# A change to a kernel

A Trainium2 kernel in Tile. Each change is traced through the code before it is run; then its result is given, and at the end why.

## The inputs

From the reference program:

~~~python
D_MODEL = 1024
BATCH = 1
SEQ = 1024
DEPTH = 2
N_MEM = 256
XA_HEADS = 4
XA_HEAD_DIM = D_MODEL // XA_HEADS
GM_CHUNK = 128
GM_INNER = D_MODEL
GM_GROUPS = 8
GM_GROUP_DIM = GM_INNER // GM_GROUPS
RW_HEAD_DIM = 64
RW_HEADS = D_MODEL // RW_HEAD_DIM
RW_DECAY_LORA = max(32, int(round(1.8 * D_MODEL ** 0.5 / 32)) * 32)
RW_AAA_LORA = max(32, int(round(1.8 * D_MODEL ** 0.5 / 32)) * 32)
RW_MV_LORA = max(32, int(round(1.3 * D_MODEL ** 0.5 / 32)) * 32)
RW_GATE_LORA = max(32, int(round(0.6 * D_MODEL ** 0.8 / 32)) * 32)
RW_GN_EPS = 64e-5
NORM_EPS = 1e-12
D_FF = -(-8 * D_MODEL // (3 * 256)) * 256
RMS_EPS = 1e-6
LN_EPS = 1e-5
kernel_name = "gmlp_rwkv7_interleaved_memxattn_sandwich"
_first_inputs = setup_inputs
_narrow_inputs = setup_inputs
~~~

The reference program's inputs, by name, type and shape:

~~~text
x: float32 [1, 1024, 1024]
mem: float32 [1, 256, 1024]
norm_gains: float32 [2, 6, 1024]
mem_norm_gains: float32 [2, 1024]
xa_wq: float32 [2, 1024, 1024]
xa_wkv: float32 [2, 1024, 2048]
xa_wo: float32 [2, 1024, 1024]
ffn_w_in: float32 [2, 1024, 5632]
ffn_w_out: float32 [2, 2816, 1024]
gm_w_in: float32 [1, 1024, 2048]
gm_b_in: float32 [1, 2048]
gm_ln_g: float32 [1, 1024]
gm_ln_b: float32 [1, 1024]
gm_w_s: float32 [1, 8, 128, 128]
gm_b_s: float32 [1, 8, 128]
gm_w_out: float32 [1, 1024, 1024]
rw_mix: float32 [1, 6, 1024]
rw_w_rkv: float32 [1, 3, 1024, 1024]
rw_w0: float32 [1, 1024]
rw_w1: float32 [1, 1024, 64]
rw_w2: float32 [1, 64, 1024]
rw_a0: float32 [1, 1024]
rw_a1: float32 [1, 1024, 64]
rw_a2: float32 [1, 64, 1024]
rw_g1: float32 [1, 1024, 160]
rw_g2: float32 [1, 160, 1024]
rw_k_k: float32 [1, 1024]
rw_k_a: float32 [1, 1024]
rw_r_k: float32 [1, 16, 64]
rw_ln_g: float32 [1, 1024]
rw_ln_b: float32 [1, 1024]
rw_w_o: float32 [1, 1024, 1024]
rw_v0: float32 [0, 1024]
rw_v1: float32 [0, 1024, 32]
rw_v2: float32 [0, 32, 1024]
~~~

## The kernel

This version passes the check below. Parts that the changes do not touch are left out, as marked.

~~~python
from contextlib import ExitStack
import concourse.bass as bass
import concourse.tile as tile
from concourse import mybir
from concourse.masks import make_identity
F32 = mybir.dt.float32
F32R = mybir.dt.float32r
BF16 = mybir.dt.bfloat16
AF = mybir.ActivationFunctionType
ALU = mybir.AluOpType
AX = mybir.AxisListType
PSUM = bass.MemoryType.PSUM
P = 128
S = 1024
D = 1024
KD = D // P
NT = S // P
D_FF = 2816
RMS_EPS = 1e-6
LN_EPS = 1e-5
class Trunk:
    def __init__(self, tc, ctx, I):
        self.tc, self.nc, self.I = tc, tc.nc, I
        nc = self.nc
        ep = ctx.enter_context
        self.const = ep(tc.tile_pool(name="const", bufs=1))
        self.sm = ep(tc.tile_pool(name="sm", bufs=20))
        self.ps = ep(tc.tile_pool(name="ps", bufs=8, space=PSUM))
        self.A = ep(tc.tile_pool(name="A", bufs=32))
        self.ident = self.const.tile([P, P], F32, name="ident")
        make_identity(nc, self.ident)
        self.junk = self.const.tile([P, 512], BF16, name="junk")
# ... lines 33 to 36 left out
    def open_main(self, wr, wp, t4):
        self.main = ExitStack()
        ep = self.main.enter_context
        self.wr = ep(self.tc.tile_pool(name="wr", bufs=wr))
        self.wp = ep(self.tc.tile_pool(name="wp", bufs=wp))
        self.t4 = ep(self.tc.tile_pool(name="t4", bufs=t4))
        self.gb = ep(self.tc.tile_pool(name="gb", bufs=2))
    def close_main(self):
        self.main.close()
    def later(self, task):
        self.tasks.append(task)
    def tick(self, n=1):
        for _ in range(n):
            if self.tasks:
                try:
                    next(self.tasks[0])
                except StopIteration:
                    self.tasks.pop(0)
    def drain(self):
        while self.tasks:
            self.tick()
    def x(self, half):
        while half not in self.xT:
            assert self.tasks
            self.tick()
        return self.xT[half]
    def order(self, n, lead):
        return [(m, 0) for m in range(lead)] + [(m, 1) for m in range(lead)] + [(m, h) for m in range(lead, n) for h in range(2)]
    def a32(self):
        return self.A.tile([P, D], F32, name="a", tag="a")
    def a32r(self):
        return self.A.tile([P, D], F32R, name="a", tag="a")
    def bank(self):
        return self.ps.tile([P, 512], F32, name="ps", tag="ps")
    def small(self, n=1):
        return self.sm.tile([P, n], F32, name="sm", tag="sm")
    def tmp(self):
        return self.t4.tile([P, D], F32, name="t4", tag="t4")
    def dram(self, shape, dtype=F32):
        self.ndram += 1
        return self.tc.dram_tile(shape, dtype, name=f"scr{self.ndram}")
    def split(self, hi, lo, src):
        self.nc.scalar.copy(hi, src)
        self.nc.vector.tensor_sub(lo, src, hi)
    def wsplit(self, dma_pairs):
        nc = self.nc
        raw = self.wr.tile([P, D], F32, name="wr", tag="wr")
        for dst, src in dma_pairs(raw):
            nc.sync.dma_start(dst, src)
        hi = self.wp.tile([P, D], F32R, name="wh", tag="wh")
        lo = self.wp.tile([P, D], F32R, name="wl", tag="wl")
        self.split(hi, lo, raw)
        return hi, lo
    def wcols(self, w, c0):
        def f(raw):
            return [(raw.rearrange("p (k c) -> p k c", k=KD),
                     w[:, c0:c0 + P].rearrange("(k p) c -> p k c", p=P))]
        hi, lo = self.wsplit(f)
        return hi.rearrange("p (k c) -> p k c", k=KD), lo.rearrange("p (k c) -> p k c", k=KD)
    def wrows(self, w, r0, c0=0):
        return self.wsplit(lambda raw: [(raw, w[r0:r0 + P, c0:c0 + D])])
    def mm3(self, out, ah, al, bh, bl, start, stop):
        nc = self.nc
        nc.tensor.matmul(out, lhsT=ah, rhs=bh, start=start, stop=False)
        nc.tensor.matmul(out, lhsT=ah, rhs=bl, start=False, stop=False)
        nc.tensor.matmul(out, lhsT=al, rhs=bh, start=False, stop=stop)
    def wrows2(self, w, r0, c0):
        def f(raw):
            return [(raw.rearrange("p (k c) -> p k c", k=2),
                     w[r0:r0 + 2 * P, c0:c0 + 512].rearrange("(k p) c -> p k c", p=P))]
        hi, lo = self.wsplit(f)
        return hi.rearrange("p (k c) -> p k c", k=2), lo.rearrange("p (k c) -> p k c", k=2)
    def proj_cols(self, w, xT, n=512, rate=1):
        ps = self.bank()
        wh, wl = w
        xh, xl = xT
        for k in range(KD):
            self.mm3(ps[:, :n], wh[:, k, :], wl[:, k, :], xh[k], xl[k], k == 0, k == KD - 1)
            if k % 4 == 3:
                self.tick(rate)
        return ps
    def rows_pass(self, xT, half, w, c0, evac, rate=1):
        xh, xl = xT
        for c in range(2):
            banks = [self.bank() for _ in range(4)]
            for kk in range(KD // 2):
                wh, wl = self.wrows2(w, kk * 2 * P, c0 + c * 512)
                for k2 in range(2):
                    k = 2 * kk + k2
                    for t in range(4):
                        ts_ = slice(t * P, (t + 1) * P)
                        self.mm3(banks[t], xh[k][:, ts_], xl[k][:, ts_], wh[:, k2, :], wl[:, k2, :], k == 0, k == KD - 1)
                    self.tick(rate)
            for t in range(4):
                evac(c, half * 4 + t, banks[t])
    def chunks(self):
        out = []
        for _ in range(2):
            tl = [self.a32r() for _ in range(KD // 2)]
            out.append([tl[k // 2][:, (k % 2) * 512:(k % 2) * 512 + 512] for k in range(KD)])
        return out
    def rstd(self, ss, scale, eps):
        nc = self.nc
        n = ss.shape[1]
        v = self.small(n)
        nc.vector.tensor_scalar(v, ss, scale, eps, op0=ALU.mult, op1=ALU.add)
        s = self.small(n)
        nc.scalar.activation(s, v, AF.Sqrt)
# ... lines 145 to 147 left out
        nc.vector.tensor_mul(t, r, r)
        nc.vector.tensor_mul(t, t, v)
        nc.vector.tensor_scalar(t, t, -0.5, 1.5, op0=ALU.mult, op1=ALU.add)
        o = self.small(n)
        nc.vector.tensor_mul(o, r, t)
        return o
    def gain_bc(self, row):
        g = self.gb.tile([P, D], F32, name="gb", tag="gb")
        self.nc.sync.dma_start(g, row.partition_broadcast(P))
        return g
    def sumsq(self, ss, src):
        for c in range(2):
            self.nc.scalar.activation(self.junk, src[:, c * 512:c * 512 + 512], AF.Square, accum_out=ss[:, c:c + 1])
    def sums(self, n):
        s = self.small(2 * n)
        return s, s.rearrange("p (c n) -> p c n", c=2)
    def rstd2(self, s, n, scale, eps):
        self.nc.vector.tensor_add(s[:, 0:n], s[:, 0:n], s[:, n:2 * n])
        return self.rstd(s[:, 0:n], scale, eps)
    def turn(self, half, xs):
        nc = self.nc
        if self.fp32_in:
            if not self.hF:
                self.hF = [self.a32() for _ in range(KD)]
            out = self.hF
        else:
            out = self.chunks()
        for k in range(KD):
            ps = self.bank()
            for t in (3, 2, 1, 0):
                nc.tensor.transpose(ps[:, t * P:(t + 1) * P], xs[t][:, k * P:(k + 1) * P], self.ident)
            if self.fp32_in:
                nc.scalar.copy(out[k][:, half * 512:half * 512 + 512], ps)
            else:
                self.split(out[0][k], out[1][k], ps)
            yield
        self.xT[half] = out
    def start(self, x, g):
        self.xT = {}
        def task(half):
            nc = self.nc
            xs = []
            s, s3 = self.sums(4)
            for i in range(4):
                t = half * 4 + i
                a = self.a32()
                nc.sync.dma_start(a, x[t * P:(t + 1) * P, :])
                xs.append(a)
            yield
            for i in range(4):
                self.sumsq(s3[:, :, i], xs[i])
            yield
            r = self.rstd2(s, 4, 1.0 / D, RMS_EPS)
            for i in range(4):
                nc.vector.scalar_tensor_tensor(out=xs[i], in0=xs[i], scalar=r[:, i:i + 1], in1=g, op0=ALU.mult, op1=ALU.mult)
            yield
            yield from self.turn(half, xs)
        for half in range(2):
            self.later(task(half))
    def closer(self, gpost_row, xin, xout, gpre_row):
        nc = self.nc
        gpost = self.gain_bc(gpost_row)
        gpre = None if gpre_row is None else self.gain_bc(gpre_row)
        self.xT, self.hF = {}, []
        fp32_in = self.fp32_in
        def close(tiles, hs, s):
            n = len(tiles)
            xr = []
            for t in tiles:
                xr.append(self.tmp())
                nc.sync.dma_start(xr[-1], xin[t * P:(t + 1) * P, :])
            yield
            r = self.rstd2(s, n, 1.0 / D, RMS_EPS)
            yield
            s, s3 = self.sums(n)
            for i, t in enumerate(tiles):
                nc.vector.scalar_tensor_tensor(out=xr[i], in0=hs[i], scalar=r[:, i:i + 1], in1=xr[i], op0=ALU.mult, op1=ALU.add)
                nc.sync.dma_start(xout[t * P:(t + 1) * P, :], xr[i])
                if gpre is not None:
                    self.sumsq(s3[:, :, i], xr[i])
                yield
            if gpre is None:
                return
            r = self.rstd2(s, n, 1.0 / D, RMS_EPS)
            yield
            for i in range(n):
                nc.vector.scalar_tensor_tensor(out=hs[i], in0=xr[i], scalar=r[:, i:i + 1], in1=gpre, op0=ALU.mult, op1=ALU.mult)
            yield
            self.fp32_in = fp32_in
            yield from self.turn(tiles[0] // 4, hs)
        close.gpost, close.follow = gpost, gpre is not None
        return close
    def out_rows(self, xT, w, close, rate=1):
        nc = self.nc
        for half in range(2):
            hs = []
            s, s3 = self.sums(4)
            def evac(c, t, ps):
                i = t % 4
                if c == 0:
                    hs.append(self.a32())
                cs = slice(c * 512, c * 512 + 512)
                nc.scalar.activation(self.junk, ps, AF.Square, accum_out=s3[:, c:c + 1, i])
                nc.vector.tensor_mul(hs[i][:, cs], ps, close.gpost[:, cs])
            self.rows_pass(xT(half), half, w, 0, evac, rate)
            self.later(close(range(half * 4, half * 4 + 4), hs, s))
    def ffn(self, w_in, w_out, mk_close):
        nc = self.nc
        y = None
        sizes = [2] * 9 + [4]
        m0 = 0
        for gi, size in enumerate(sizes):
            first, last = gi == 0, gi == len(sizes) - 1
            group, ws, hf = [], [], []
            for m, half in self.order(size, size if first else 0):
                if half == 0:
                    ws.append((self.wcols(w_in, (m0 + m) * P), self.wcols(w_in, D_FF + (m0 + m) * P)))
                    hf.append(self.tmp())
                    group.append((self.a32r(), self.a32r()))
                sl = slice(half * 512, half * 512 + 512)
                pg = self.proj_cols(ws[m][0], self.x(half))
                pu = self.proj_cols(ws[m][1], self.x(half))
                h = hf[m][:, sl]
                nc.scalar.activation(h, pg, AF.Silu)
                nc.vector.tensor_mul(h, h, pu)
                if first:
                    self.split(group[m][0][:, sl], group[m][1][:, sl], h)
                elif half == 1:
                    self.split(*group[m], hf[m])
            group = [(hh, hl, self.wrows(w_out, (m0 + m) * P)) for m, (hh, hl) in enumerate(group)]
            m0 += size
            if first:
                y = [self.a32() for _ in range(NT)]
            if last:
                close = mk_close()
                n = 4 if close.follow else 1
            for t in range(NT):
                ts_ = slice(t * P, (t + 1) * P)
                if last and t % n == 0:
                    s, s3 = self.sums(n)
                for c in range(2):
                    cs = slice(c * 512, c * 512 + 512)
                    ps = self.bank()
                    for i, (hh, hl, (wh, wl)) in enumerate(group):
                        self.mm3(ps, hh[:, ts_], hl[:, ts_], wh[:, cs], wl[:, cs], i == 0, i == size - 1)
                    if first:
                        nc.vector.tensor_copy(y[t][:, cs], ps)
                    else:
                        nc.vector.tensor_add(y[t][:, cs], ps, y[t][:, cs])
                    if last:
                        nc.scalar.activation(self.junk, y[t][:, cs], AF.Square, accum_out=s3[:, c:c + 1, t % n])
                        nc.vector.tensor_mul(y[t][:, cs], y[t][:, cs], close.gpost[:, cs])
                    self.tick()
                if last and t % n == n - 1:
                    self.later(close(range(t - n + 1, t + 1), y[t - n + 1:t + 1], s))
    def params(self, parts):
        nc = self.nc
        n = sum(a.shape[0] for a in parts)
        rows = self.tmp()
        at = 0
        for a in parts:
            nc.sync.dma_start(rows[at:at + a.shape[0], 0:P], a)
            at += a.shape[0]
        ps = self.bank()
        nc.tensor.transpose(ps[:, :n], rows[:n, 0:P], self.ident[:n, :n])
        out = self.const.tile([P, n], F32, name="pcol")
        nc.vector.tensor_copy(out, ps[:, :n])
        return out
    def gmlp(self, w_in, b_in, ln_b, w_s, b_s, w_out, bu, lng, mk_close):
        nc = self.nc
        ws = self.tmp()
        wsv = ws.rearrange("t (g s) -> t g s", g=KD)
        nc.sync.dma_start(wsv, w_s.rearrange("g t s -> t g s"))
        nc.gpsimd.affine_select(out=wsv, in_=wsv, pattern=[[0, KD], [-1, P]], base=0, channel_multiplier=1,
                                compare_op=ALU.is_ge, fill=0.0)
        wt = self.tmp()
        wth, wtl = self.a32r(), self.a32r()
        for j in range(2):
            ps = self.bank()
            for i in range(4):
                g = 4 * j + i
                nc.tensor.transpose(ps[:, i * P:(i + 1) * P], ws[:, g * P:(g + 1) * P], self.ident)
            js = slice(j * 512, j * 512 + 512)
            nc.vector.tensor_copy(wt[:, js], ps)
            self.split(wth[:, js], wtl[:, js], wt[:, js])
        q = self.a32()
        lb = self.gain_bc(ln_b)
        bs = self.gain_bc(b_s.rearrange("g t -> (g t)"))
        for j in range(2):
            ps = self.bank()
            for i in range(4):
                gs = slice((4 * j + i) * P, (4 * j + i + 1) * P)
                nc.tensor.matmul(ps[:, i * P:(i + 1) * P], lhsT=lb[:, gs], rhs=wt[:, gs], start=True, stop=True)
            js = slice(j * 512, j * 512 + 512)
            nc.vector.tensor_add(q[:, js], ps, bs[:, js])
        bv = self.gain_bc(b_in[D:])
        mixed = [self.a32() for _ in range(KD)]
        def gate(half, vs):
            s = self.small(4)
            for i in range(4):
                nc.scalar.activation(vs[i], vs[i], AF.Gelu, accum_out=s[:, i:i + 1])
                yield
            nm = self.small(4)
            nc.vector.tensor_scalar_mul(nm, s, -1.0 / D)
            ss, ss3 = self.sums(4)
            for i in range(4):
                for c in range(2):
                    nc.scalar.activation(self.junk, vs[i][:, c * 512:c * 512 + 512], AF.Square, bias=nm[:, i:i + 1],
                                         accum_out=ss3[:, c:c + 1, i])
            yield
            r = self.rstd2(ss, 4, 1.0 / D, LN_EPS)
            yield
            for i in range(4):
                nc.vector.tensor_scalar(vs[i], vs[i], nm[:, i:i + 1], r[:, i:i + 1], op0=ALU.add, op1=ALU.mult)
                vh, vl = self.a32r(), self.a32r()
                self.split(vh, vl, vs[i])
                yield
                ts_ = slice((half * 4 + i) * P, (half * 4 + i + 1) * P)
                for j in range(2):
                    pm = self.bank()
                    for g4 in range(4):
                        gs = slice((4 * j + g4) * P, (4 * j + g4 + 1) * P)
                        self.mm3(pm[:, g4 * P:(g4 + 1) * P], vh[:, gs], vl[:, gs], wth[:, gs], wtl[:, gs], True, True)
                    for g4 in range(4):
                        g = 4 * j + g4
                        nc.vector.scalar_tensor_tensor(out=mixed[g][:, ts_], in0=pm[:, g4 * P:(g4 + 1) * P], scalar=lng[:, g:g + 1],
                                                       in1=q[:, g * P:(g + 1) * P], op0=ALU.mult, op1=ALU.add)
                    yield
        for half in range(2):
            vs = []
            def evac(c, t, ps):
                cs = slice(c * 512, c * 512 + 512)
                if c == 0:
                    vs.append(self.tmp())
                nc.vector.tensor_add(vs[t % 4][:, cs], ps, bv[:, cs])
            self.rows_pass(self.x(half), half, w_in, D, evac)
            self.later(gate(half, vs))
        prod = [self.chunks(), self.chunks()]
        ws = []
        for m, half in self.order(KD, 4):
            if half == 0:
                ws.append(self.wcols(w_in, m * P))
            elif m == 0:
                self.drain()
            ps = self.proj_cols(ws[m], self.x(half))
            nc.scalar.activation(ps, ps, AF.Gelu, bias=bu[:, m:m + 1])
            f = mixed[m][:, half * 512:half * 512 + 512]
            nc.vector.tensor_mul(f, f, ps)
            if half == 1:
                for i in range(2):
                    self.split(prod[i][0][m], prod[i][1][m], mixed[m][:, i * 512:i * 512 + 512])
        self.out_rows(lambda half: prod[half], w_out, mk_close())
    def mem_kv(self, mem, g_row, wkv):
        nc = self.nc
        gm = self.a32()
        nc.sync.dma_start(gm, g_row.partition_broadcast(P))
        ms = []
        s, s3 = self.sums(2)
        for t in range(2):
            a = self.a32()
            nc.sync.dma_start(a, mem[t * P:(t + 1) * P, :])
            self.sumsq(s3[:, :, t], a)
            ms.append(a)
        r = self.rstd2(s, 2, 1.0 / D, RMS_EPS)
        for t in range(2):
            nc.vector.scalar_tensor_tensor(out=ms[t], in0=ms[t], scalar=r[:, t:t + 1], in1=gm, op0=ALU.mult, op1=ALU.mult)
        mh = [self.a32r() for _ in range(2)]
        ml = [self.a32r() for _ in range(2)]
        for j in range(4):
            ps = self.bank()
            for i in range(2):
                k = 2 * j + i
                for t in range(2):
                    nc.tensor.transpose(ps[:, i * 256 + t * P:i * 256 + (t + 1) * P], ms[t][:, k * P:(k + 1) * P], self.ident)
            js = slice((j % 2) * 512, (j % 2) * 512 + 512)
            self.split(mh[j // 2][:, js], ml[j // 2][:, js], ps)
        mk = lambda tl, k: tl[k // 4][:, (k % 4) * 256:(k % 4) * 256 + 256]
        kv = self.dram([4, P, 2, 1024])
        for h in range(4):
            kt = self.t4.tile([P, 2, 512], F32R, name="t4", tag="t4")
            for dt in range(2):
                ps = self.proj_cols(self.wcols(wkv, (2 * h + dt) * P), [[mk(x, k) for k in range(KD)] for x in (mh, ml)], 256)
                ds = slice(dt * 256, dt * 256 + 256)
                self.split(kt[:, 0, ds], kt[:, 1, ds], ps[:, :256])
            nc.gpsimd.dma_start(kv[h, :, :, 0:512], kt)
        banks = [[self.bank() for _ in range(2)] for _ in range(2)]
        for k in range(KD):
            wh, wl = self.wrows(wkv, k * P, D)
            for mt in range(2):
                a = slice(mt * P, (mt + 1) * P)
                for c in range(2):
                    cs = slice(c * 512, c * 512 + 512)
                    self.mm3(banks[mt][c], mk(mh, k)[:, a], mk(ml, k)[:, a], wh[:, cs], wl[:, cs], k == 0, k == KD - 1)
            self.tick()
        for mt in range(2):
            vt = [self.t4.tile([P, 4, 256], F32R, name="t4", tag="t4") for _ in range(2)]
            for c in range(2):
                self.split(*[v[:, 2 * c:2 * c + 2, :].rearrange("p h d -> p (h d)") for v in vt], banks[mt][c])
            for i in range(2):
                nc.gpsimd.dma_start(kv[:, :, i, 512 + mt * 256:512 + mt * 256 + 256].rearrange("h p d -> p h d"), vt[i])
        return kv
    def xattn(self, kv, wq, wo, mk_close):
        nc = self.nc
        q, ws = [], []
        for m, half in self.order(KD, 4):
            if half == 0:
                ws.append(self.wcols(wq, m * P))
                q.append(self.a32())
            ps = self.proj_cols(ws[m], self.x(half))
            nc.scalar.copy(q[m][:, half * 512:half * 512 + 512], ps)
        self.drain()
        oc = [[[], []], [[], []]]
        scale = 1.0 / 16.0
        def load(half, h):
            kvh, kvl = self.a32r(), self.a32r()
            nc.gpsimd.dma_start(kvh, kv[h, :, 0])
            nc.gpsimd.dma_start(kvl, kv[h, :, 1])
            qh, ql = self.a32r(), self.a32r()
            for dt in range(2):
                ds = slice(dt * 512, dt * 512 + 512)
                self.split(qh[:, ds], ql[:, ds], q[2 * h + dt][:, half * 512:half * 512 + 512])
            return {"kv": (kvh, kvl), "q": (qh, ql)}
        def scores(T, tp):
            kvh, kvl = T["kv"]
            qh, ql = T["q"]
            if tp == 0:
                T["p"] = self.tmp()
            ps = self.bank()
            for i in range(2):
                for dt in range(2):
                    ts_ = slice(dt * 512 + (tp * 2 + i) * P, dt * 512 + (tp * 2 + i + 1) * P)
                    ms = slice(dt * 256, dt * 256 + 256)
                    self.mm3(ps[:, i * 256:i * 256 + 256], qh[:, ts_], ql[:, ts_], kvh[:, ms], kvl[:, ms], dt == 0, dt == 1)
            mx, nm, sm, rs = [self.small(2) for _ in range(4)]
            nc.vector.tensor_reduce(mx, ps.rearrange("p (i m) -> p i m", i=2), axis=AX.X, op=ALU.max)
# ... lines 483 to 490 left out
        def turn(T, tp):
            if tp == 0:
                T["pt"] = [self.a32r().rearrange("p (m t) -> p m t", m=2) for _ in range(2)]
            p = T["p"][:, tp * 512:tp * 512 + 512]
            pt = self.bank()
            for mc in range(2):
                for i in range(2):
                    nc.tensor.transpose(pt[:, mc * 256 + i * P:mc * 256 + (i + 1) * P],
                                        p[:, i * 256 + mc * P:i * 256 + (mc + 1) * P], self.ident)
            ds = slice(tp * 256, tp * 256 + 256)
            self.split(T["pt"][0][:, :, ds], T["pt"][1][:, :, ds], pt.rearrange("p (m t) -> p m t", m=2))
# ... lines 502 to 531 left out
        for _ in heads(0):
            pass
        self.later(heads(1))
        def xT(half):
            if half == 1:
                self.drain()
            return oc[half]
        self.out_rows(xT, wo, mk_close(), 2)
    def rwkv_consts(self, pool):
        nc = self.nc
        self.mask = pool.tile([P, 2, 1, 64], F32, name="mask")
        nc.gpsimd.memset(self.mask, 1.0)
        for r in (0, 64):
            for c, base in ((0, -1), (1, 0)):
                v = self.mask[r:r + 64, c, 0, :]
                nc.gpsimd.affine_select(out=v, in_=v, pattern=[[1, 64]], base=base, channel_multiplier=-1,
                                        compare_op=ALU.is_ge, fill=0.0)
        self.chunk_on = pool.tile([P, 512], BF16, name="chunk_on")
        nc.gpsimd.memset(self.chunk_on, 1.0)
        nc.gpsimd.memset(self.chunk_on.rearrange("p (c t) -> p c t", t=64)[:, :, 0:1], 0.0)
    def mixed(self, half, i, kk, C):
        nc = self.nc
        lo = half * 512
# ... lines 555 to 565 left out
    def shifted(self, out, half, i, C):
        xh, xl = [], []
        for kk in range(KD // 2):
            for x, y in zip((xh, xl), self.mixed(half, i, kk, C)):
                x += [y[:, :512], y[:, 512:]]
            yield
        out[half] = xh, xl
    def lora_in(self, w, c0, n, reps):
        m = reps * n
        def f(raw):
            v = raw[:, 0:KD * m].rearrange("p (k c) -> p k c", k=KD)
            return [(v[:, :, r * n:r * n + n], w[:, c0:c0 + n].rearrange("(k p) c -> p k c", p=P)) for r in range(reps)]
        nc = self.nc
        raw = self.wr.tile([P, D], F32, name="wr", tag="wr")
        for dst, src in f(raw):
            nc.sync.dma_start(dst, src)
        hi = self.wp.tile([P, D], F32R, name="wh", tag="wh")
        lo = self.wp.tile([P, D], F32R, name="wl", tag="wl")
        self.split(hi[:, :KD * m], lo[:, :KD * m], raw[:, :KD * m])
        return [x[:, :KD * m].rearrange("p (k c) -> p k c", k=KD) for x in (hi, lo)]
    def lora_stack(self, w, r0, n):
        nc = self.nc
        raw = self.wr.tile([P, D], F32, name="wr", tag="wr")
        for r in range(2):
            nc.sync.dma_start(raw[r * n:r * n + n, :], w[r0:r0 + n, :])
        st = self.a32r()
        nc.scalar.copy(st[0:2 * n, :], raw[0:2 * n, :])
        nc.vector.tensor_sub(st[n:2 * n, :], raw[n:2 * n, :], st[n:2 * n, :])
        return st
# ... lines 595 to 608 left out
        for ps, (w, n, reps, func, hi, lo) in zip(banks, parts):
# ... lines 610 to 618 left out
    def rwkv_keys(self, W, C, d, half, x):
# ... lines 620 to 639 left out
        ps = self.bank()
# ... lines 641 to 644 left out
        nc.sync.dma_start(d["rn"][:, sl], rn[0:16, :512])
    def rwkv_cols(self, w, d, half, x, rate=1):
        nc = self.nc
        for m in range(KD):
            rt = self.tmp()[:, :512]
            ps = self.proj_cols(self.wcols(w, m * P), x, rate=rate)
            nc.scalar.copy(rt, ps)
            nc.sync.dma_start(d[m, :, half * 512:half * 512 + 512], rt)
    def rwkv_rows(self, w, d, half, x):
        nc = self.nc
        vs = []
        def evac(c, t, ps):
            if c == 0:
                vs.append(self.tmp())
            v = vs[t % 4]
            nc.scalar.copy(v[:, c * 512:c * 512 + 512], ps)
            if c == 1:
                nc.sync.dma_start(d[t * P:(t + 1) * P, :], v)
        self.rows_pass(x, half, w, 0, evac)
    def rwkv_project(self, W, C, before_last, D_):
# ... lines 665 to 669 left out
        self.sel = self.const.tile([P, 2], F32, name="sel")
# ... lines 671 to 690 left out
        G = {}
        def gate():
            wA = self.lora_in(W["g1"], 0, P, 1)
            wB = self.lora_in(W["g1"], P, 32, 2)
            gt = G["t"] = [self.a32r() for _ in range(4)]
            for half in range(2):
                yield from self.lora_mid(half, 5, C, [(wA, P, 1, AF.Sigmoid, gt[0], gt[1]), (wB, 32, 2, AF.Sigmoid, gt[2], gt[3])])
        xs = [{}, {}, {}]
# ... lines 699 to 702 left out
        for _ in self.shifted(xs[0], 0, 1, C):
            pass
        for u, (j, half) in enumerate(units):
# ... lines 706 to 723 left out
        def gate_out():
            gh, gl, gh2, gl2 = G["t"]
            g2h, g2l = self.wrows(W["g2"], 0)
            st = self.lora_stack(W["g2"], P, 32)
            for m in range(KD):
                ms = slice(m * P, (m + 1) * P)
                o = self.tmp()
                for half in range(2):
                    sl = slice(half * 512, half * 512 + 512)
                    ps = self.bank()
                    self.mm3(ps, g2h[:, ms], g2l[:, ms], gh[:, sl], gl[:, sl], True, False)
                    nc.tensor.matmul(ps, lhsT=st[0:64, ms], rhs=gh2[0:64, sl], start=False, stop=False)
                    nc.tensor.matmul(ps, lhsT=st[0:32, ms], rhs=gl2[0:32, sl], start=False, stop=True)
                    nc.scalar.copy(o[:, sl], ps)
                nc.sync.dma_start(d["g"][m], o)
                self.tick(2)
        return d, gate_out
    def rwkv_prep(self, R, B, pi, p, half, d, C):
        nc = self.nc
        T = B["T"][pi] = {}
        sl = slice(half * 512, half * 512 + 512)
        ck = lambda x: x.rearrange("p (c t) -> p c t", t=64)
        tt = lambda: R["tt"].tile([P, 512], F32, name="tt", tag="tt")
        ld = {}
        for n in ("sig", "k", "rn", "a", "r"):
            x = ld[n] = R["ld"].tile([P, 512], F32, name="ld", tag="ld")
# ... lines 750 to 773 left out
        T["D"] = R["D"].tile([P, 9], F32, name="D", tag="D")
        nc.vector.tensor_mul(T["D"][:, 0:7], ck(ee)[:, 0:7, 63], em[:, 1:8])
        nc.vector.tensor_copy(T["D"][:, 7:8], ck(ee)[:, 7, 63:64])
        nc.vector.tensor_copy(T["D"][:, 8:9], em[:, 0:1])
        AR = T["AR"] = self.A.tile([P, 8, 2, 64], F32, name="ar", tag="a")
        trans = lambda shape: R["bk"].tile(shape, F32, name="bk", tag="bk") if "bk" in R else self.A.tile(shape, F32, name="bk", tag="a")
        BK = trans([P, 8, 2, 64])
# ... lines 781 to 790 left out
        T["bo"] = R["D"].tile([P, 8], F32, name="bo", tag="bo")
        nc.scalar.copy(T["bo"], pb[:, 0:8])
        GA = trans([P, 2, 8, 64])
        T["GR"] = self.A.tile([P, 2, 8, 64], F32, name="gr", tag="a")
        T["BT"] = self.A.tile([P, 8, P], F32, name="bt", tag="a")
# ... lines 796 to 816 left out
        UV = T["UV"] = self.A.tile([P, 8, 2, 64], F32, name="uv", tag="a")
# ... lines 818 to 827 left out
    def rwkv_batch(self):
        return {"T": [None] * 4,
                "D1": self.dram([2, 4, 2, 8, 32, 32]),
                "D2": self.dram([2, 4, 2, 8, 32, 32]),
                "D3": self.dram([4, 2, 8, 32, 32]), "D4": self.dram([4, 2, 8, 32, 32])}
    def rwkv_solve(self, R, B):
        nc = self.nc
        fl = lambda x: x.rearrange("b p h c i t -> (b p h c) (i t)")
        A = R["inv"].tile([P, 32, 32], F32, name="invA", tag="invA")
        nc.sync.dma_start(A.rearrange("p i t -> p (i t)"), fl(B["D1"]))
        Z = R["inv"].tile([P, 32, 32], F32, name="invZ", tag="invZ")
        nc.gpsimd.memset(Z, 0.0)
        nc.gpsimd.memset(Z.rearrange("p i t -> p (i t)")[:, 0:1024:33], 1.0)
        yield
        pend = None
        for i in range(31):
            for t in range(i + 1, min(i + 3, 32)):
                nc.vector.scalar_tensor_tensor(out=Z[:, 0:i + 1, t], in0=Z[:, 0:i + 1, i], scalar=A[:, i, t:t + 1], in1=Z[:, 0:i + 1, t],
                                               op0=ALU.mult, op1=ALU.add)
            if pend:
                nc.vector.tensor_add(pend[0], pend[0], pend[1])
                pend = None
            n = 29 - i
            if n > 0:
                pr = R["inv"].tile([P, 256], F32, name="invP", tag="invP", bufs=3)[:, 0:(i + 1) * n].rearrange("p (j t) -> p j t", j=i + 1)
                nc.gpsimd.tensor_mul(pr, Z[:, 0:i + 1, i:i + 1].broadcast_to([P, i + 1, n]),
                                     A[:, i:i + 1, i + 3:32].broadcast_to([P, i + 1, n]))
                pend = Z[:, 0:i + 1, i + 3:32], pr
            yield
        X = R["inv"].tile([64, 32, 32], F32, name="invX", tag="invA")
        nc.gpsimd.tensor_copy(X, Z[0:64].rearrange("p j t -> p t j"))
        nc.sync.dma_start(fl(B["D2"]), Z.rearrange("p i t -> p (i t)"))
        nc.sync.dma_start(B["D3"].rearrange("p h c i t -> (p h c) (i t)"), X.rearrange("p i t -> p (i t)"))
        yield
    def rwkv_merge(self, R, B):
        nc = self.nc
        for pi, T in enumerate(B["T"]):
            r0 = 64 * (pi % 2)
            if r0 == 0:
                zt = R["z"].tile([P, 2, 8, 64], F32, name="z", tag="z")
# ... lines 868 to 870 left out
            x1 = R["x1"].tile([32, 2, 2, 8, 32], F32, name="x1", tag="x1")
# ... lines 872 to 883 left out
            tt = R["x1"].tile([P, 512], F32, name="x1t", tag="x1t")
# ... lines 885 to 894 left out
    def rwkv_chunks(self, R, B, ps_, half, states):
        nc = self.nc
        Ts = B["T"]
        for pi, p in enumerate(ps_):
            if half == 0:
                states[p] = [R["st"].tile([P, P], F32, name="s", tag=f"s{p}", bufs=2) for _ in range(2)]
# ... lines 901 to 906 left out
        for c in range(8):
            for pi, p in enumerate(ps_):
                T = Ts[pi]
                AR, UV, Z, BT, GR = T["AR"], T["UV"], T["Z"], T["BT"], T["GR"]
# ... lines 911 to 915 left out
                rs = R["st"].tile([P, P], F32, name="rs", tag="rs", bufs=4)
# ... lines 917 to 936 left out
                if not last:
# ... lines 938 to 942 left out
                    else:
                        ds = R["st"].tile([P, P], F32, name="ds", tag="ds", bufs=4)
# ... lines 945 to 951 left out
    def rwkv_post(self, R, B, pi, p, half, d, C):
        nc = self.nc
        T = B["T"][pi]
        sl = slice(half * 512, half * 512 + 512)
        ld = lambda n: R["ld"].tile([P, 512], F32, name=n, tag="ld")
        vt, g = ld("vt"), ld("g")
# ... lines 958 to 975 left out
        ps = self.bank()
        for t in range(4):
            nc.tensor.transpose(ps[:, t * P:(t + 1) * P], yc[:, t * P:(t + 1) * P], self.ident)
        nc.scalar.activation(z, ps, AF.Identity, scale=C["ln_g"][:, p:p + 1], bias=C["ln_b"][:, p:p + 1])
        pv = self.bank()
        for t in range(4):
            nc.tensor.transpose(pv[:, t * P:(t + 1) * P], vt[:, t * P:(t + 1) * P], self.ident)
        nc.vector.tensor_add(z, z, pv)
        nc.gpsimd.tensor_mul(z, z, g)
        nc.sync.dma_start(d["z"][p, :, sl], z)
        yield
    def rwkv(self, W, C, filler, mk_close):
        nc = self.nc
        batches = [(ps_, half) for half in range(2) for ps_ in ((0, 1, 2, 3), (4, 5, 6, 7))]
        B = [self.rwkv_batch() for _ in batches]
        R, states = {}, {}
        stack = ExitStack()
        def pool(n, bufs):
            R[n] = stack.enter_context(self.tc.tile_pool(name="r" + n, bufs=bufs))
        def prep(b):
            for pi, p in enumerate(batches[b][0]):
                yield from self.rwkv_prep(R, B[b], pi, p, batches[b][1], D_[0], C)
        def chunks(b):
            yield from self.rwkv_merge(R, B[b])
            yield from self.rwkv_chunks(R, B[b], *batches[b], states)
        def post(b):
            for pi, p in enumerate(batches[b][0]):
                yield from self.rwkv_post(R, B[b], pi, p, batches[b][1], D_[0], C)
                B[b]["T"][pi] = None
        def run(*gens, rate=1):
            for g in gens:
                for _ in g:
                    self.tick(rate)
        D_ = []
        def before_last():
            self.close_main()
            for n, bufs in (("ld", 6), ("tt", 4), ("inv", 1), ("D", 8)):
                pool(n, bufs)
            self.rwkv_consts(stack.enter_context(self.tc.tile_pool(name="rconst", bufs=1)))
            self.open_main(2, 3, 2)
            self.later(prep(0))
        d, gate_out = self.rwkv_project(W, C, before_last, D_)
        self.drain()
        self.later(self.rwkv_solve(R, B[0]))
        gate_out()
        filler()
        self.drain()
        self.close_main()
        for n, bufs in (("bk", 4), ("z", 2), ("x1", 1), ("st", 1)):
            pool(n, bufs)
        self.later(prep(1))
        run(chunks(0), rate=2)
        self.drain()
        self.later(self.rwkv_solve(R, B[1]))
        run(post(0), prep(2))
        self.drain()
        self.later(self.rwkv_solve(R, B[2]))
        run(chunks(1), post(1), prep(3))
        self.drain()
        self.later(self.rwkv_solve(R, B[3]))
        run(chunks(2), post(2))
        self.drain()
        run(chunks(3), post(3))
        stack.close()
        self.open_main(3, 5, 4)
        zc = []
        for half in range(2):
            xh, xl = self.chunks()
            for kk in range(KD // 2):
                t = self.tmp()
                nc.sync.dma_start(t.rearrange("p (k t) -> p k t", k=2),
                                  d["z"][2 * kk:2 * kk + 2, :, half * 512:half * 512 + 512].rearrange("k p t -> p k t"))
                for k2 in range(2):
                    self.split(xh[2 * kk + k2], xl[2 * kk + k2], t[:, k2 * 512:k2 * 512 + 512])
            zc.append((xh, xl))
        self.out_rows(lambda half: zc[half], W["o"], mk_close())
    def rwkv_params(self, cols):
        nc = self.nc
        C = {"mix": cols[:, 0:48]}
        for i, n in enumerate(("w0", "a0", "k_k", "k_a", "r_k", "ln_g", "ln_b")):
            C[n] = cols[:, 48 + 8 * i:56 + 8 * i]
        C["omm"] = self.const.tile([P, 48], F32, name="omm")
        nc.vector.tensor_scalar(C["omm"], C["mix"], -1.0, 1.0, op0=ALU.mult, op1=ALU.add)
        C["omka"] = self.const.tile([P, KD], F32, name="omka")
        nc.vector.tensor_scalar(C["omka"], C["k_a"], -1.0, 1.0, op0=ALU.mult, op1=ALU.add)
        return C
def trunk(tc, ctx, I, out):
    T = Trunk(tc, ctx, I)
    ng = I["norm_gains"]
    rows = lambda a: a.rearrange("(m p) -> m p", p=P)
    cols = T.params([rows(I["gm_b_in"][0][:D]), rows(I["gm_ln_g"][0]), I["rw_mix"][0].rearrange("i (m p) -> (i m) p", p=P)]
                    + [rows(I["rw_" + n][0]) for n in ("w0", "a0", "k_k", "k_a")]
                    + [rows(I["rw_r_k"][0].rearrange("h n -> (h n)"))]
                    + [rows(I["rw_" + n][0]) for n in ("ln_g", "ln_b")])
    C = T.rwkv_params(cols[:, 16:])
    W = {"rkv": I["rw_w_rkv"][0], "o": I["rw_w_o"][0]}
    for n in ("w1", "w2", "a1", "a2", "g1", "g2"):
        W[n] = I["rw_" + n][0]
    xs = [I["x"][0]] + [T.dram([S, D]) for _ in range(5)] + [out[0]]
    gains = [ng[i, j] for i in range(2) for j in range(6)] + [None]
    def mk(n):
        def f():
            T.fp32_in = n == 2
            return T.closer(gains[2 * n + 1], xs[n], xs[n + 1], gains[2 * n + 2])
        return f
    T.start(xs[0], T.gain_bc(gains[0]))
    kvs = [T.mem_kv(I["mem"][0], I["mem_norm_gains"][0], I["xa_wkv"][0])]
    for i in range(2):
        if i == 0:
            T.gmlp(I["gm_w_in"][0], I["gm_b_in"][0], I["gm_ln_b"][0], I["gm_w_s"][0], I["gm_b_s"][0], I["gm_w_out"][0],
                   cols[:, 0:8], cols[:, 8:16], mk(0))
        else:
            T.rwkv(W, C, lambda: kvs.append(T.mem_kv(I["mem"][0], I["mem_norm_gains"][1], I["xa_wkv"][1])), mk(3))
        T.xattn(kvs[i], I["xa_wq"][i], I["xa_wo"][i], mk(3 * i + 1))
        T.ffn(I["ffn_w_in"][i], I["ffn_w_out"][i], mk(3 * i + 2))
    T.drain()
    T.close_main()
_INS = ["x", "mem", "norm_gains", "mem_norm_gains", "xa_wq", "xa_wkv", "xa_wo", "ffn_w_in", "ffn_w_out",
        "gm_w_in", "gm_b_in", "gm_ln_g", "gm_ln_b", "gm_w_s", "gm_b_s", "gm_w_out",
        "rw_mix", "rw_w_rkv", "rw_w0", "rw_w1", "rw_w2", "rw_a0", "rw_a1", "rw_a2", "rw_g1", "rw_g2",
        "rw_k_k", "rw_k_a", "rw_r_k", "rw_ln_g", "rw_ln_b", "rw_w_o"]
def kernel(**inputs):
# ... lines 1098 to 1101 left out
    arrays, I = {}, {}
    for name in _INS:
        a = np.ascontiguousarray(inputs[name])
        arrays[f"in_{name}"] = a
        I[name] = nc.dram_tensor(f"in_{name}", a.shape, mybir.dt.from_np(a.dtype), kind="ExternalInput").ap()
    out = nc.dram_tensor("out", (1, S, D), F32, kind="ExternalOutput").ap()
    with tile.TileContext(nc, schedule_with_timeline_sim=True) as tc, ExitStack() as ctx:
        trunk(tc, ctx, I, out)
    r = run_bass_kernel_spmd(nc, [arrays], core_ids=[0])
    return r.results[0]["out"]
~~~

## The check

Each version is built for the chip and then run in the instruction-level simulator with its race detector on. The run must end, and the outputs must be finite and agree with the reference within bounds. A version can fail by a data race, a semaphore race, a deadlock, NaN or inf, wrong values, a read of memory that it has not written, or a refusal by the build. The simulator fills memory that was never written with NaN and refuses most reads of bytes that still belong to an earlier tile. Tile gives a tile its slot at its first write; tiles of one tag take their slots in the order in which the code first writes them, while other ready work may be reordered; a deadlock over slots is found when the kernel is built.

## Change 1, to the kernel above

~~~diff
--- before.py
+++ after.py
@@ -151,8 +151,9 @@
         o = self.small(n)
         nc.vector.tensor_mul(o, r, t)
         return o
-    def gain_bc(self, row):
-        g = self.gb.tile([P, D], F32, name="gb", tag="gb")
+    def gain_bc(self, row, g=None):
+        if g is None:
+            g = self.gb.tile([P, D], F32, name="gb", tag="gb")
         self.nc.sync.dma_start(g, row.partition_broadcast(P))
         return g
     def sumsq(self, ss, src):
@@ -187,7 +188,6 @@
         def task(half):
             nc = self.nc
             xs = []
-            s, s3 = self.sums(4)
             for i in range(4):
                 t = half * 4 + i
                 a = self.a32()
@@ -195,12 +195,11 @@
                 xs.append(a)
             yield
             for i in range(4):
-                self.sumsq(s3[:, :, i], xs[i])
-            yield
-            r = self.rstd2(s, 4, 1.0 / D, RMS_EPS)
-            for i in range(4):
-                nc.vector.scalar_tensor_tensor(out=xs[i], in0=xs[i], scalar=r[:, i:i + 1], in1=g, op0=ALU.mult, op1=ALU.mult)
-            yield
+                s, s3 = self.sums(1)
+                self.sumsq(s3[:, :, 0], xs[i])
+                r = self.rstd2(s, 1, 1.0 / D, RMS_EPS)
+                nc.vector.scalar_tensor_tensor(out=xs[i], in0=xs[i], scalar=r, in1=g, op0=ALU.mult, op1=ALU.mult)
+                yield
             yield from self.turn(half, xs)
         for half in range(2):
             self.later(task(half))
@@ -239,17 +238,20 @@
         return close
     def out_rows(self, xT, w, close, rate=1):
         nc = self.nc
+        x = xT(0)
         for half in range(2):
             hs = []
             s, s3 = self.sums(4)
-            def evac(c, t, ps):
+            def evac(c, t, ps, hs=hs, s3=s3):
                 i = t % 4
                 if c == 0:
                     hs.append(self.a32())
                 cs = slice(c * 512, c * 512 + 512)
                 nc.scalar.activation(self.junk, ps, AF.Square, accum_out=s3[:, c:c + 1, i])
                 nc.vector.tensor_mul(hs[i][:, cs], ps, close.gpost[:, cs])
-            self.rows_pass(xT(half), half, w, 0, evac, rate)
+            self.rows_pass(x, half, w, 0, evac, rate)
+            if half == 0:
+                x = xT(1)
             self.later(close(range(half * 4, half * 4 + 4), hs, s))
     def ffn(self, w_in, w_out, mk_close):
         nc = self.nc
@@ -297,7 +299,7 @@
                     if last:
                         nc.scalar.activation(self.junk, y[t][:, cs], AF.Square, accum_out=s3[:, c:c + 1, t % n])
                         nc.vector.tensor_mul(y[t][:, cs], y[t][:, cs], close.gpost[:, cs])
-                    self.tick()
+                    self.tick(2 if last else 1)
                 if last and t % n == n - 1:
                     self.later(close(range(t - n + 1, t + 1), y[t - n + 1:t + 1], s))
     def params(self, parts):
@@ -313,36 +315,43 @@
         out = self.const.tile([P, n], F32, name="pcol")
         nc.vector.tensor_copy(out, ps[:, :n])
         return out
-    def gmlp(self, w_in, b_in, ln_b, w_s, b_s, w_out, bu, lng, mk_close):
-        nc = self.nc
-        ws = self.tmp()
-        wsv = ws.rearrange("t (g s) -> t g s", g=KD)
-        nc.sync.dma_start(wsv, w_s.rearrange("g t s -> t g s"))
-        nc.gpsimd.affine_select(out=wsv, in_=wsv, pattern=[[0, KD], [-1, P]], base=0, channel_multiplier=1,
-                                compare_op=ALU.is_ge, fill=0.0)
-        wt = self.tmp()
-        wth, wtl = self.a32r(), self.a32r()
-        for j in range(2):
-            ps = self.bank()
-            for i in range(4):
-                g = 4 * j + i
-                nc.tensor.transpose(ps[:, i * P:(i + 1) * P], ws[:, g * P:(g + 1) * P], self.ident)
-            js = slice(j * 512, j * 512 + 512)
-            nc.vector.tensor_copy(wt[:, js], ps)
-            self.split(wth[:, js], wtl[:, js], wt[:, js])
-        q = self.a32()
-        lb = self.gain_bc(ln_b)
-        bs = self.gain_bc(b_s.rearrange("g t -> (g t)"))
-        for j in range(2):
-            ps = self.bank()
-            for i in range(4):
-                gs = slice((4 * j + i) * P, (4 * j + i + 1) * P)
-                nc.tensor.matmul(ps[:, i * P:(i + 1) * P], lhsT=lb[:, gs], rhs=wt[:, gs], start=True, stop=True)
-            js = slice(j * 512, j * 512 + 512)
-            nc.vector.tensor_add(q[:, js], ps, bs[:, js])
+    def gmlp(self, w_in, b_in, ln_b, w_s, b_s, w_out, bu, lng, between, mk_close):
+        nc = self.nc
+        E = {}
+        def setup():
+            ws = self.a32()
+            wsv = ws.rearrange("t (g s) -> t g s", g=KD)
+            nc.sync.dma_start(wsv, w_s.rearrange("g t s -> t g s"))
+            nc.gpsimd.affine_select(out=wsv, in_=wsv, pattern=[[0, KD], [-1, P]], base=0, channel_multiplier=1,
+                                    compare_op=ALU.is_ge, fill=0.0)
+            wt = self.a32()
+            wth, wtl = self.a32r(), self.a32r()
+            for j in range(2):
+                ps = self.bank()
+                for i in range(4):
+                    g = 4 * j + i
+                    nc.tensor.transpose(ps[:, i * P:(i + 1) * P], ws[:, g * P:(g + 1) * P], self.ident)
+                js = slice(j * 512, j * 512 + 512)
+                nc.vector.tensor_copy(wt[:, js], ps)
+                self.split(wth[:, js], wtl[:, js], wt[:, js])
+            q = self.a32()
+            lb = self.gain_bc(ln_b, self.a32())
+            bs = self.gain_bc(b_s.rearrange("g t -> (g t)"), self.a32())
+            for j in range(2):
+                ps = self.bank()
+                for i in range(4):
+                    gs = slice((4 * j + i) * P, (4 * j + i + 1) * P)
+                    nc.tensor.matmul(ps[:, i * P:(i + 1) * P], lhsT=lb[:, gs], rhs=wt[:, gs], start=True, stop=True)
+                js = slice(j * 512, j * 512 + 512)
+                nc.vector.tensor_add(q[:, js], ps, bs[:, js])
+            E["w"] = wth, wtl, q
+            yield
         bv = self.gain_bc(b_in[D:])
-        mixed = [self.a32() for _ in range(KD)]
         def gate(half, vs):
+            if half == 0:
+                E["mixed"] = [self.a32() for _ in range(KD)]
+            mixed = E["mixed"]
+            wth, wtl, q = E["w"]
             s = self.small(4)
             for i in range(4):
                 nc.scalar.activation(vs[i], vs[i], AF.Gelu, accum_out=s[:, i:i + 1])
@@ -373,6 +382,7 @@
                         nc.vector.scalar_tensor_tensor(out=mixed[g][:, ts_], in0=pm[:, g4 * P:(g4 + 1) * P], scalar=lng[:, g:g + 1],
                                                        in1=q[:, g * P:(g + 1) * P], op0=ALU.mult, op1=ALU.add)
                     yield
+            E[half] = True
         for half in range(2):
             vs = []
             def evac(c, t, ps):
@@ -381,23 +391,27 @@
                     vs.append(self.tmp())
                 nc.vector.tensor_add(vs[t % 4][:, cs], ps, bv[:, cs])
             self.rows_pass(self.x(half), half, w_in, D, evac)
+            if half == 0:
+                between()
+                self.later(setup())
             self.later(gate(half, vs))
         prod = [self.chunks(), self.chunks()]
         ws = []
         for m, half in self.order(KD, 4):
             if half == 0:
                 ws.append(self.wcols(w_in, m * P))
-            elif m == 0:
-                self.drain()
             ps = self.proj_cols(ws[m], self.x(half))
+            while half not in E:
+                self.tick()
             nc.scalar.activation(ps, ps, AF.Gelu, bias=bu[:, m:m + 1])
+            mixed = E["mixed"]
             f = mixed[m][:, half * 512:half * 512 + 512]
             nc.vector.tensor_mul(f, f, ps)
             if half == 1:
                 for i in range(2):
                     self.split(prod[i][0][m], prod[i][1][m], mixed[m][:, i * 512:i * 512 + 512])
         self.out_rows(lambda half: prod[half], w_out, mk_close())
-    def mem_kv(self, mem, g_row, wkv):
+    def mem_in(self, mem, g_row, out):
         nc = self.nc
         gm = self.a32()
         nc.sync.dma_start(gm, g_row.partition_broadcast(P))
@@ -406,25 +420,34 @@
         for t in range(2):
             a = self.a32()
             nc.sync.dma_start(a, mem[t * P:(t + 1) * P, :])
-            self.sumsq(s3[:, :, t], a)
             ms.append(a)
+        yield
+        for t in range(2):
+            self.sumsq(s3[:, :, t], ms[t])
+        yield
         r = self.rstd2(s, 2, 1.0 / D, RMS_EPS)
         for t in range(2):
             nc.vector.scalar_tensor_tensor(out=ms[t], in0=ms[t], scalar=r[:, t:t + 1], in1=gm, op0=ALU.mult, op1=ALU.mult)
+        yield
         mh = [self.a32r() for _ in range(2)]
         ml = [self.a32r() for _ in range(2)]
         for j in range(4):
             ps = self.bank()
             for i in range(2):
                 k = 2 * j + i
-                for t in range(2):
+                for t in (1, 0):
                     nc.tensor.transpose(ps[:, i * 256 + t * P:i * 256 + (t + 1) * P], ms[t][:, k * P:(k + 1) * P], self.ident)
             js = slice((j % 2) * 512, (j % 2) * 512 + 512)
             self.split(mh[j // 2][:, js], ml[j // 2][:, js], ps)
+            yield
+        out += [mh, ml]
+    def mem_kv(self, mem, wkv):
+        nc = self.nc
+        mh, ml = mem
         mk = lambda tl, k: tl[k // 4][:, (k % 4) * 256:(k % 4) * 256 + 256]
         kv = self.dram([4, P, 2, 1024])
         for h in range(4):
-            kt = self.t4.tile([P, 2, 512], F32R, name="t4", tag="t4")
+            kt = self.A.tile([P, 2, 512], F32R, name="a", tag="a")
             for dt in range(2):
                 ps = self.proj_cols(self.wcols(wkv, (2 * h + dt) * P), [[mk(x, k) for k in range(KD)] for x in (mh, ml)], 256)
                 ds = slice(dt * 256, dt * 256 + 256)
@@ -440,7 +463,7 @@
                     self.mm3(banks[mt][c], mk(mh, k)[:, a], mk(ml, k)[:, a], wh[:, cs], wl[:, cs], k == 0, k == KD - 1)
             self.tick()
         for mt in range(2):
-            vt = [self.t4.tile([P, 4, 256], F32R, name="t4", tag="t4") for _ in range(2)]
+            vt = [self.A.tile([P, 4, 256], F32R, name="a", tag="a") for _ in range(2)]
             for c in range(2):
                 self.split(*[v[:, 2 * c:2 * c + 2, :].rearrange("p h d -> p (h d)") for v in vt], banks[mt][c])
             for i in range(2):
@@ -1014,20 +1037,19 @@
             self.rwkv_consts(stack.enter_context(self.tc.tile_pool(name="rconst", bufs=1)))
             self.open_main(2, 3, 2)
             self.later(prep(0))
+        filler()
         d, gate_out = self.rwkv_project(W, C, before_last, D_)
         self.drain()
         self.later(self.rwkv_solve(R, B[0]))
         gate_out()
-        filler()
-        self.drain()
         self.close_main()
         for n, bufs in (("bk", 4), ("z", 2), ("x1", 1), ("st", 1)):
             pool(n, bufs)
-        self.later(prep(1))
-        run(chunks(0), rate=2)
+        run(prep(1))
         self.drain()
         self.later(self.rwkv_solve(R, B[1]))
-        run(post(0), prep(2))
+        run(chunks(0), post(0))
+        run(prep(2))
         self.drain()
         self.later(self.rwkv_solve(R, B[2]))
         run(chunks(1), post(1), prep(3))
@@ -1079,13 +1101,22 @@
             return T.closer(gains[2 * n + 1], xs[n], xs[n + 1], gains[2 * n + 2])
         return f
     T.start(xs[0], T.gain_bc(gains[0]))
-    kvs = [T.mem_kv(I["mem"][0], I["mem_norm_gains"][0], I["xa_wkv"][0])]
+    kvs = []
+    mem = {}
+    def mem_in(i):
+        mem[i] = []
+        T.later(T.mem_in(I["mem"][0], I["mem_norm_gains"][i], mem[i]))
+    def mem_kv(i):
+        while not mem[i]:
+            T.tick()
+        kvs.append(T.mem_kv(mem[i], I["xa_wkv"][i]))
     for i in range(2):
+        mem_in(i)
         if i == 0:
             T.gmlp(I["gm_w_in"][0], I["gm_b_in"][0], I["gm_ln_b"][0], I["gm_w_s"][0], I["gm_b_s"][0], I["gm_w_out"][0],
-                   cols[:, 0:8], cols[:, 8:16], mk(0))
+                   cols[:, 0:8], cols[:, 8:16], lambda: mem_kv(0), mk(0))
         else:
-            T.rwkv(W, C, lambda: kvs.append(T.mem_kv(I["mem"][0], I["mem_norm_gains"][1], I["xa_wkv"][1])), mk(3))
+            T.rwkv(W, C, lambda: mem_kv(1), mk(3))
         T.xattn(kvs[i], I["xa_wq"][i], I["xa_wo"][i], mk(3 * i + 1))
         T.ffn(I["ffn_w_in"][i], I["ffn_w_out"][i], mk(3 * i + 2))
     T.drain()
~~~

### Trace

1. Hunks in order.
 - `gain_bc` takes an optional target.
 - `start` normalises per tile with `sums(1)`.
 - `out_rows` calls `xT(1)` before `later(close)` and binds `hs, s3` as defaults.
 - `ffn` ticks twice in the last group.
 - `gmlp`: the setup becomes a task whose temporaries use tag "a"; `mixed` is made in `gate(0)`; a wait on `E` replaces the drain; `between` runs after half 0.
 - `mem_kv` is split into `mem_in` (a task) and `mem_kv`; `kt`, `vt` move from "t4" to "a".
 - `rwkv`: `filler()` comes first, and `prep(1)` runs wholly before `chunks(0)`.
 - `trunk`: `mem` dict and closures.

2. `gain_bc` and `start`. `sums(1)` gives `small(2)`, viewed [P,2,1]; `s3[:, :, 0]` is [P,2], and `ss[:, c:c+1]` takes columns 0 and 1. `rstd2(s, 1, ...)` adds column 1 into column 0, so `r` is [P,1], a legal per-partition scalar. Both columns are written by the two `accum_out` squares before the add. Values are unchanged.

3. Is `x(0)` still satisfied? `task(0)` yields 1 + 4 + 8 times and sets `self.xT[0]` on the last tick. `task(1)` needs 14 ticks. `rows_pass` for half 0 ticks 2·4·2 = 16 times, so `task(1)` ends and `mem_in` gets two. `mem_kv(0)` then loops `while not mem[i]: T.tick()`, and `out += [mh, ml]` runs on the generator's final tick. The FIFO has that task at its head, so the loop ends and `x(1)` is already present.

4. Who writes `E` before it is read? `between(); self.later(setup())` precedes `self.later(gate(half, vs))`, and tasks run from the head. `setup` stores `E["w"]` on its first tick, before `gate(0)` starts. `E["mixed"]` is created by `gate(0)`. The product loop runs `while half not in E: self.tick()`; `E[half] = True` is the generator's last line, so at (0,0) all eight `mixed` tiles have columns 0–511 written, and at (0,1) columns 512–1023. The removed drain, at (0,1), guarded just the second of these. Half 0 is multiplied while `gate(1)` writes the other columns of the same tiles; Tile tracks those accesses, and they are disjoint.

5. Tag "a", 32 slots, in gmlp. After half 0: xT 16, `gm` and two `ms` 3, total 19. `mem_in` adds mh, ml: 23, then 20 once gm and ms are read. `kt` and `vt` rotate on top. After `mem_kv`: 16. `setup` adds ws, wt, wth, wtl, q, lb, bs: 23, falling to 19. `gate` adds vh, vl and mixed 8: 29. It fits.

6. In the product loop, a first write at m=6 counts xT 16, mixed 2 and prod 16, which makes 34. Is that a slot cycle? The m=7 projections read xT using only tags "ps", "wr", "wh" and "wl", so they may run ahead while the prod write waits; xT is then released. The old kernel has the same tile lifetimes here. No cycle.

7. Tag "t4" in gmlp: its size is set in left-out lines. With setup ahead, `gate(0)` has had only 6 of the 8 ticks before the c=0 evacuation of half 1, so `vs[0]` has not yet been split. If t4 were below 8, could evacuation wait for a split that waits for a bank? The c=0 and c=1 groups would hold all 8 banks. The vh/vl split of `vs[0]` needs only "a" slots, which step 5 leaves free; that releases a t4 slot, one evacuation completes, and its bank goes to `pm`. No cycle for any plausible size, and moving ws, wt, kt out lowers pressure.

8. `mem_kv` dtypes: `kt` [P,2,512] F32R is 4 KiB, the slot size of "a". Its DMA stays on `nc.gpsimd`; the Trainium skill's DMA page puts a DMA whose source and destination dtypes differ on GpSimd only, so the placement holds. Transposing `t` in order (1, 0) fills the same disjoint columns, and nothing accumulates.

9. `out_rows`. In xattn, `xT(1)` drains `heads(1)`. Formerly `close(0)` was queued behind those heads, so the heads came first there too. Now `close(0)` runs under `rows_pass` of half 1, which offers 16·2 = 32 ticks against about 18 needed. Slots of "a": oc[1] 8, hs 4+4, new chunks 8, total 24. `oc[1]` is filled by the drain before its read. Default binding keeps each half's own `hs` and `s3`. Closed.

10. `ffn` with 2 ticks: the first close joins the queue after t=3 and gets 16 ticks over t=4..7. Group 8, y 8 and hF 8 make 24 slots. `closer` resets `self.xT` only after all projections of the last group. Nothing stale is read.

11. `rwkv`: `filler()` needs `mem[1]`; its task lies behind the ffn closes, so the loop finishes those first, setting both `xT` halves and `hF`. The main pools are open then. hF 8 + mem 4 + kt fits.

12. `rwkv`: without the drain, `solve(0)` is partly emitted when `close_main` runs. `rwkv_solve` takes tiles only from `R["inv"]`, on `stack`, opened before the current main. `run(prep(1))` and then `self.drain()` finish it before `chunks(0)` merges D2 and D3. `solve(1)` is queued after `prep(1)` has written its D1.

13. Does `prep(1)`, whole before `chunks(0)`, overfill "a"? The visible tiles are AR, GR, BT, UV per pair: 16 per batch, 32 for two. "D" and "bo" are 8 of 8. BK and GA go to "bk". Left-out prep lines could hold more, but `run(chunks(1), post(1), prep(3))` already ends with batch 2 fully live and batch 3 prepared before `chunks(2)`: the same occupancy, in an unchanged line. `post(0)` then precedes `prep(2)`, freeing batch 0.

14. Weighing: no fault was found on any schedule. The riskiest new access is the read of `mixed` in the product loop, closed by `while half not in E: self.tick()`; next is `prep(1)` at 32 slots, closed by the `prep(3)` occupancy. What remains is hidden slot pressure in left-out lines. A pass is forecast.

Verdict before the run: it passes the check (chance of passing: 82 in 100).

### Result

The version passed the check.

## Why change 1 passed

A near version deadlocked:

~~~text
DeadlockException: Deadlock detected!
Tile t4_1172 (needed by I-1173, InstDMACopy from kernel.py::323) is waiting for a slot of tag 't4' (without tag= or offset=, a tile's tag is its name) of pool 't4' (bufs=4); all of that tag's slots are held by t4_484, t4_486, t4_488, t4_490.
Tile gb_1197 (needed by I-1198, InstDMACopy from kernel.py::156) is waiting for a slot of tag 'gb' (without tag= or offset=, a tile's tag is its name) of pool 'gb' (bufs=2); all of that tag's slots are held by gb_113, gb_1195.
[cut]
~~~

From that version to this one:

~~~diff
--- before.py
+++ after.py
@@ -152,6 +152,7 @@
         nc.vector.tensor_mul(o, r, t)
         return o
-    def gain_bc(self, row):
-        g = self.gb.tile([P, D], F32, name="gb", tag="gb")
+    def gain_bc(self, row, g=None):
+        if g is None:
+            g = self.gb.tile([P, D], F32, name="gb", tag="gb")
         self.nc.sync.dma_start(g, row.partition_broadcast(P))
         return g
@@ -319,10 +320,10 @@
         E = {}
         def setup():
-            ws = self.tmp()
+            ws = self.a32()
             wsv = ws.rearrange("t (g s) -> t g s", g=KD)
             nc.sync.dma_start(wsv, w_s.rearrange("g t s -> t g s"))
             nc.gpsimd.affine_select(out=wsv, in_=wsv, pattern=[[0, KD], [-1, P]], base=0, channel_multiplier=1,
                                     compare_op=ALU.is_ge, fill=0.0)
-            wt = self.tmp()
+            wt = self.a32()
             wth, wtl = self.a32r(), self.a32r()
             for j in range(2):
@@ -335,6 +336,6 @@
                 self.split(wth[:, js], wtl[:, js], wt[:, js])
             q = self.a32()
-            lb = self.gain_bc(ln_b)
-            bs = self.gain_bc(b_s.rearrange("g t -> (g t)"))
+            lb = self.gain_bc(ln_b, self.a32())
+            bs = self.gain_bc(b_s.rearrange("g t -> (g t)"), self.a32())
             for j in range(2):
                 ps = self.bank()
@@ -382,4 +383,5 @@
                                                        in1=q[:, g * P:(g + 1) * P], op0=ALU.mult, op1=ALU.add)
                     yield
+            E[half] = True
         for half in range(2):
             vs = []
@@ -399,7 +401,7 @@
             if half == 0:
                 ws.append(self.wcols(w_in, m * P))
-            elif m == 0:
-                self.drain()
             ps = self.proj_cols(ws[m], self.x(half))
+            while half not in E:
+                self.tick()
             nc.scalar.activation(ps, ps, AF.Gelu, bias=bu[:, m:m + 1])
             mixed = E["mixed"]
~~~

The fragile place is `setup()`, now a task queued after half 0 of the first `rows_pass`. In the near version `ws = self.tmp()` asked for tag "t4". The message gives that pool bufs=4 and four holders, likely the four `vs` tiles of half 0. They are released only after `gate(0)` runs `self.split(vh, vl, vs[i])`. `vh` and `vl` carry tag "a", and `setup()` writes `wth`, `wtl`, `q` under that tag earlier in the code. By the rule in the check's text, tiles of one tag are first written in code order. So `ws` waits for `vs`, `vs` for `vh`, `vh` for `wth`, and `wth` for `ws`.

The second line, gb_1197, is likely `bs`, held off by `lb` (gb_1195) and likely `bv` (gb_113). `lb` waits for the matmul reading `wt`, so it looks like a consequence; "gb" alone was not run.

`ws = self.a32()` and `wt = self.a32()` cut the cycle: `setup()` then needs no "t4" slot, step 5 counts 29 of 32 slots of tag "a" up to the gates (the 34 of step 6 come later, in the product loop), and half 1's `vs` wait only for splits. In the original kernel `ws` was also `self.tmp()`, but it was made before any `vs` existed. The build found the cycle, so no program reached a chip.

The trace in hindsight. Step 7 decided it: it saw that half 0's `vs` are freed by a split that needs only "a" slots, and that `ws` and `wt` had left "t4". It did not see that this move is necessary: it called it lower pressure and did not trace the order of first writes in tag "a". It also rested on an unknown size; the message prints bufs=4, and the pass settles that this suffices. Step 13 rested on left-out `rwkv_prep` lines and on the unchanged `run(chunks(1), post(1), prep(3))`; the pass settles that doubt for the build.

To carry over. When setup code becomes a task queued behind work that fills a pool, check whether its first tile takes a slot of that pool, and whether the work freeing those slots must first write tiles of a tag which the setup writes earlier in the code.
